# A change to a kernel

A Trainium2 kernel in Tile for eight cores. Each change is traced through the code before it is run; then its result is given, and at the end why.

## The inputs

From the reference program:

~~~python
D_MODEL = 2048
BATCH = 1
SEQ = 512
DEPTH = 1
CHUNK = 64
D_RNN = D_MODEL
LRU_HEADS = 8
LRU_BLOCK = D_RNN // LRU_HEADS
LRU_C = 8.0
CONV_W = 4
D_POOL = D_MODEL // 2
POOL_WINDOWS = (2, 4, 8, 16)
POOL_GROUPS = len(POOL_WINDOWS)
POOL_GW = D_POOL // POOL_GROUPS
N_BRANCH = 2
D_IN = 2 * D_RNN + D_POOL + N_BRANCH * D_MODEL
D_FF = 5632
FFN_CONV_W = 3
N_ADA = 6
EPS = 1e-6
kernel_name = "hybrid_rglru_pool_streaming_trunk"
_drawn_inputs = setup_float32
def setup_float32(seed: int = 0) -> dict:
    key = jax.random.key(0)
    ks = jax.random.split(key, 32)
    L, D = DEPTH, D_MODEL
    f32 = jnp.float32
    def nrm(k, shape, fan_in, mult=1.0):
        return jax.random.normal(k, shape, f32) * (mult * fan_in ** -0.5)
    def small(k, shape, s=0.02):
        return jax.random.normal(k, shape, f32) * s
    u = jax.random.uniform(ks[10], (L, D_RNN), f32, 0.9, 0.999)
    sig = u ** (1.0 / LRU_C)
    lam = jnp.log(sig) - jnp.log1p(-sig)
    return {
        "x": jax.random.normal(ks[0], (BATCH, SEQ, D), f32),
        "c": jax.random.normal(ks[1], (BATCH, D), f32),
        "ada_w": nrm(ks[2], (L, D, N_ADA * D), D, 0.5),
        "ada_b": small(ks[3], (L, N_ADA * D)),
        "norm_mix_g": 1.0 + small(ks[4], (L, D)),
        "w_in": nrm(ks[5], (L, D, D_IN), D),
        "b_in": small(ks[6], (L, D_IN)),
        "conv_w": nrm(ks[7], (L, CONV_W, D_RNN), CONV_W),
        "conv_b": small(ks[8], (L, D_RNN)),
        "lru_wa": nrm(ks[9], (L, LRU_HEADS, LRU_BLOCK, LRU_BLOCK), LRU_BLOCK),
        "lru_ba": small(ks[11], (L, D_RNN)),
        "lru_wx": nrm(ks[12], (L, LRU_HEADS, LRU_BLOCK, LRU_BLOCK), LRU_BLOCK),
        "lru_bx": small(ks[13], (L, D_RNN)),
        "lru_lambda": lam,
        "pool_w": nrm(ks[14], (L, POOL_GROUPS, POOL_GW, POOL_GW), POOL_GW),
        "pool_b": small(ks[15], (L, D_POOL)),
        "pool_scale": 1.0 + small(ks[16], (L, D_POOL), 0.1),
        "proj_a": nrm(ks[17], (L, D_RNN, D), D_RNN),
        "proj_b": nrm(ks[18], (L, D_POOL, D), D_POOL),
        "w_out": nrm(ks[19], (L, D, D), D),
        "norm_ffn_g": 1.0 + small(ks[20], (L, D)),
        "w_up": nrm(ks[21], (L, D, 2 * D_FF), D),
        "ffn_conv_w": nrm(ks[22], (L, FFN_CONV_W, 2 * D_FF), FFN_CONV_W),
        "ffn_conv_b": small(ks[23], (L, 2 * D_FF)),
        "w_down": nrm(ks[24], (L, D_FF, D), D_FF),
        "final_g": 1.0 + small(ks[25], (D,)),
    }
def setup_float32(seed=0):
    import zlib
    import numpy as np
    out = dict(_drawn_inputs(seed))
    spreads = {}
    factors = {'norm_mix_g': 8.0,
     'b_in': 4.934,
     'conv_b': 4.944,
     'lru_wa': 2.674,
     'lru_ba': 45.294,
     'lru_bx': 21.689,
     'pool_b': 22.136,
     'pool_scale': 3.803,
     'norm_ffn_g': 8.0,
     'ffn_conv_b': 8.0,
     'final_g': 2.718}
    for name, (base, spread) in spreads.items():
        noise = np.random.default_rng([zlib.crc32(name.encode()), seed]).standard_normal(out[name].shape)
        drawn = base * np.exp(spread * noise) if base else spread * noise
        out[name] = jnp.asarray(drawn.astype(out[name].dtype))
    for name, factor in factors.items():
        out[name] = (out[name] * factor).astype(out[name].dtype)
    return out
def setup_inputs():
    return {k: jnp.asarray(v).astype(jnp.bfloat16) for k, v in setup_float32(0).items()}
~~~

## The kernel

This version passes the check below.

~~~python
import numpy as np
import ml_dtypes
import concourse.bass as bass
import concourse.tile as tile
from concourse import mybir
AX = ("core_a", "core_b", "hbm")
ACT = mybir.ActivationFunctionType
ALU = mybir.AluOpType
BF = mybir.dt.bfloat16
F32 = mybir.dt.float32
GROUPS = [list(range(8))]
EPS = 1e-6
PE_ = mybir.EngineType.PE
POOL_ = mybir.EngineType.Pool
SP_ = mybir.EngineType.SP
ACT_ = mybir.EngineType.Activation
def input_shard_spec():
    return {
        "conv_w": (None, None, AX),
        "conv_b": (None, AX),
        "lru_wa": (None, AX, None, None),
        "lru_wx": (None, AX, None, None),
        "lru_ba": (None, AX),
        "lru_bx": (None, AX),
        "lru_lambda": (None, AX),
        "proj_a": (None, None, AX),
        "proj_b": (None, None, AX),
        "w_out": (None, None, AX),
        "norm_ffn_g": (None, AX),
        "pool_w": (None, ("core_a", "core_b"), None, "hbm"),
        "pool_b": (None, AX),
        "pool_scale": (None, AX),
        "w_down": (None, AX, None),
    }
def _tables():
    wins = [2, 4, 8, 16]
    pt = np.zeros((8, 128, 24), np.float32)
    for r in range(8):
        w = wins[r // 2]
        for l, lv in enumerate((1, 2, 4, 8)):
            pt[r, :, l] = 1.0 if w > lv else 0.0
        pt[r, :, 4] = 1.0 / w
        for t in range(16):
            pt[r, :, 8 + t] = w / min(t + 1, w)
    sel = np.zeros((128, 8, 128), np.float32)
    for R in range(8):
        for a in range(16):
            for cb in range(8):
                sel[R * 16 + a, cb, a * 8 + cb] = 1.0
    bo = np.zeros((128, 128), np.float32)
    for q in range(128):
        for s in range(128):
            bo[q, s] = 1.0 / 2048 if q // 8 == s // 8 else 0.0
    sel8 = np.zeros((8, 128), np.float32)
    for q in range(128):
        sel8[q % 8, q] = 1.0
    return pt, sel.reshape(128, 1024), bo, sel8
def kernel(tc, ins, outs):
    nc = tc.nc
    out = outs[0]
    pid = nc.partition_id()
    pt_np, sel_np, bo_np, sel8_np = _tables()
    bf = ml_dtypes.bfloat16
    d_pt = nc.inline_tensor(pt_np, name="pooltab")
    d_sel = nc.inline_tensor(sel_np.astype(bf), name="selbig")
    d_bo = nc.inline_tensor(bo_np, name="blockones")
    d_sel8 = nc.inline_tensor(sel8_np, name="sel8")
    d_id = nc.inline_tensor(np.eye(128, dtype=np.float32).astype(bf), name="ident")
    import contextlib
    es = contextlib.ExitStack()
    with es:
        cp = es.enter_context(tc.tile_pool(name="const", bufs=1))
        wp = es.enter_context(tc.tile_pool(name="wts", bufs=1))
        ap_ = es.enter_context(tc.tile_pool(name="acts", bufs=1))
        tp = es.enter_context(tc.tile_pool(name="tmp", bufs=2))
        wq = es.enter_context(tc.tile_pool(name="wq", bufs=9))
        pp = es.enter_context(tc.tile_pool(name="psum", bufs=8, space=bass.MemoryType.PSUM))
        def ps(dt=F32, w=512):
            return pp.tile([128, w], dt, tag="ps", name="ps")
        es.enter_context(tc.manual_schedule(engines={PE_, POOL_, SP_, ACT_}))
        xall = ap_.tile([128, 4, 2048], BF, name="xall", tag="R1")
        xn = [xall[:, t, :] for t in range(4)]
        c16 = cp.tile([16, 128], BF, name="c16")
        nc.sync.dma_start(out=c16[:], in_=ins["c"][0].rearrange("(r p) -> r p", p=128))
        nc.scalar.dma_start(out=xn[0], in_=ins["x"][0, 0:128, :])
        ident = cp.tile([128, 128], BF, name="ident")
        nc.sync.dma_start(out=ident[:], in_=d_id[:, :])
        nc.scalar.dma_start(out=xn[1], in_=ins["x"][0, 128:256, :])
        for t in (2, 3):
            nc.sync.dma_start(out=xn[t], in_=ins["x"][0, t * 128 : (t + 1) * 128, :])
        vg28 = cp.tile([28, 128], BF, name="vg28")
        nc.scalar.dma_start(out=vg28[0:16, :], in_=ins["norm_mix_g"][0].rearrange("(r p) -> r p", p=128))
        nc.scalar.dma_start(
            out=vg28[16:28, :],
            in_=ins["ada_b"][0].rearrange("(s c) -> s c", s=6)[:, bass.ds(pid * 256, 256)].rearrange("s (r p) -> s r p", p=128),
        )
        adav = ins["ada_w"][0].rearrange("(j p) (s c) -> p j s c", p=128, s=6)
        ada = {}
        def hold(dst, src):
            nc.vector.tensor_copy(dst, src)
        def ada_load(sg, split=1, gate=None, pool=None):
            t = (pool or wq).tile([128, 16, 256], BF, name=f"ada{sg}", tag="w8" if pool is None else "R0")
            q = 16 // split
            if gate is not None:
                hold(t[0:1, 0, 0:1], gate)
            for i in range(split):
                nc.sync.dma_start(
                    out=t[:, i * q : (i + 1) * q, :], in_=adav[:, i * q : (i + 1) * q, sg, bass.ds(pid * 256, 256)]
                )
            ada[sg] = t
        ada_load(1, 2)
        ada_load(0, 2)
        v2a = cp.tile([21, 128], BF, name="v2a")
        v2b = cp.tile([8, 128], BF, name="v2b")
        v3 = cp.tile([64, 128], BF, name="v3")
        nc.vector.memset(v3[:], 0.0)
        def rows(v2, eng, r0, n, src):
            eng.dma_start(out=v2[r0 : r0 + n, :], in_=src.rearrange("(r p) -> r p", p=128))
        b_in = ins["b_in"][0]
        nc.gpsimd.dma_start(out=v2a[0:8, :], in_=ins["conv_w"][0].rearrange("k (r p) -> (k r) p", p=128))
        rows(v2a, nc.gpsimd, 8, 2, ins["conv_b"][0])
        nc.gpsimd.dma_start(
            out=v2a[16:20, :],
            in_=b_in[0:4096].rearrange("(s c) -> s c", s=2)[:, bass.ds(pid * 256, 256)].rearrange("s (r p) -> s r p", p=128),
        )
        rows(v2a, nc.gpsimd, 20, 1, b_in[bass.ds(pid * 128 + 4096, 128)])
        rows(v2a, nc.gpsimd, 10, 2, ins["lru_ba"][0])
        rows(v2a, nc.gpsimd, 12, 2, ins["lru_bx"][0])
        rows(v2a, nc.gpsimd, 14, 2, ins["lru_lambda"][0])
        w_in = ins["w_in"][0].rearrange("(j p) c -> p j c", p=128)
        def wload(name, src, ncol, split=1, gate=None):
            t = wq.tile([128, 16, ncol], BF, name=name, tag="w8") if ncol == 256 else ap_.tile([128, 16, ncol], BF, name=name, tag="X")
            q = 16 // split
            for i in range(split):
                if gate is not None and i == split - 1:
                    hold(t[0:1, i * q, 0:1], gate)
                nc.sync.dma_start(out=t[:, i * q : (i + 1) * q, :], in_=src[:, i * q : (i + 1) * q, :])
            return t
        ones8 = cp.tile([8, 128], F32, name="ones8")
        nc.vector.memset(ones8[:], 1.0 / 2048)
        epst = cp.tile([128, 1], F32, name="epst")
        nc.vector.memset(epst[:], EPS)
        onesb = cp.tile([128, 1], BF, name="onesb")
        nc.vector.memset(onesb[:], 1.0)
        cact = cp.tile([16, 128], BF, name="cact")
        nc.scalar.activation(cact[:], c16[:], ACT.Silu)
        identf = cp.tile([128, 128], F32, name="identf")
        nc.vector.tensor_copy(identf[:], ident[:])
        pst = ps(BF)
        nc.tensor.transpose(pst[:, 0:16], cact[:], ident[0:16, 0:16])
        cT = cp.tile([128, 16], BF, name="cT")
        nc.vector.tensor_copy(cT[:], pst[:, 0:16])
        vg = cp.tile([128, 28], F32, name="vg")
        nc.tensor.transpose(pst[:, 16:44], vg28[:], ident[0:28, 0:28])
        nc.vector.tensor_copy(vg[:], pst[:, 16:44])
        hT = ap_.tile([128, 16, 512], BF, name="hT", tag="H")
        sst_ = []
        jnk = ap_.tile([128, 2, 2048], BF, name="jnk", tag="PT")
        def xnorm(t):
            junk = jnk[:, t % 2, :]
            ss = tp.tile([128, 1], F32, name="ssx", bufs=4)
            if t < 2:
                nc.vector.tensor_tensor_reduce(
                    out=junk, in0=xn[t], in1=xn[t], scale=1.0 / 2048, scalar=0.0, op0=ALU.mult, op1=ALU.add, accum_out=ss[:]
                )
            else:
                nc.scalar.activation(junk, xn[t], ACT.Square, scale=float(2048 ** -0.5), accum_out=ss[:])
            sst_.append(ss)
        def xnorm2(t):
            ss = sst_[t]
            rr = tp.tile([128, 1], F32, name="rrx")
            nc.scalar.activation(rr[:], ss[:], ACT.Sqrt, bias=epst[:])
            nc.vector.reciprocal(rr[:], rr[:])
            nc.vector.tensor_scalar(out=xn[t], in0=xn[t], scalar1=rr[:], scalar2=None, op0=ALU.mult)
        def xtrans(t):
            for q in range(4):
                p = ps(BF)
                for i in range(4):
                    j = q * 4 + i
                    nc.tensor.transpose(p[:, i * 128 : (i + 1) * 128], xn[t][:, j * 128 : (j + 1) * 128], ident[:])
                dst = hT[:, q * 4 : q * 4 + 4, t * 128 : (t + 1) * 128]
                src = p[:].rearrange("p (i f) -> p i f", i=4)
                if t >= 2 and q % 2:
                    nc.scalar.copy(dst, src)
                else:
                    nc.vector.tensor_copy(dst, src)
        xnorm(0)
        xnorm2(0)
        xnorm(1)
        xnorm2(1)
        xnorm(2)
        xnorm2(2)
        xnorm(3)
        xnorm2(3)
        xtrans(0)
        xtrans(1)
        def matvec(sg, dst):
            wt = ada[sg]
            p = [ps(), ps()]
            for j in range(16):
                for m in range(2):
                    nc.tensor.matmul(
                        p[m][:, 0:1], lhsT=wt[:, j, m * 128 : (m + 1) * 128], rhs=cT[:, j : j + 1],
                        start=(j == 0), stop=(j == 15),
                    )
            for m in range(2):
                nc.vector.tensor_add(dst[:, m : m + 1], p[m][:, 0:1], vg[:, 16 + 2 * sg + m : 17 + 2 * sg + m])
        modo = cp.tile([128, 6, 2], F32, name="modo")
        matvec(1, modo[:, 0, :])
        xtrans(2)
        matvec(0, modo[:, 1, :])
        xtrans(3)
        modall = ap_.tile([128, 8, 2, 2], F32, name="modall")
        with tc.collective(replica_groups=GROUPS, shared_outs=[modall[:]], sems=1) as cc:
            sm = cc.sems
            inc = cc.remote_dma_broadcast_einops(modall[:], modo[:, 0:2, :], remote_sem=sm[0], repeat="R p s m -> S p R s m")
            cc.wait_inc(sm[0], inc, acquire=[modall[:]])
        nc.gpsimd.dma_start(
            out=v2b[0:4, :],
            in_=b_in[5120:9216].rearrange("(s c) -> s c", s=2)[:, bass.ds(pid * 256, 256)].rearrange("s (r p) -> s r p", p=128),
        )
        rows(v2b, nc.gpsimd, 4, 2, ins["norm_ffn_g"][0])
        rows(v2b, nc.gpsimd, 6, 1, ins["pool_b"][0])
        rows(v2b, nc.gpsimd, 7, 1, ins["pool_scale"][0])
        pwo = wp.tile([128, 2, 128], BF, name="pwo")
        nc.gpsimd.dma_start(out=pwo[:], in_=ins["pool_w"][0, 0].rearrange("(j p) c -> p j c", p=128))
        xo = ap_.tile([128, 4, 256], BF, name="xo", tag="S0")
        nc.gpsimd.dma_start(
            out=xo[:], in_=ins["x"][0].rearrange("(t p) c -> p t c", p=128)[:, :, bass.ds(pid * 256, 256)]
        )
        fcw, fcb = ins["ffn_conv_w"][0], ins["ffn_conv_b"][0].rearrange("(k c) -> k c", k=1)
        for k0, src in ((0, fcw), (3, fcb)):
            nk = src.shape[0]
            for base, off in ((0, 0), (20, 5632)):
                nc.gpsimd.dma_start(
                    out=v3[base + k0 * 5 : base + (k0 + nk) * 5, :],
                    in_=src[:, bass.ds(pid * 704 + off, 640)].rearrange("k (r p) -> k r p", p=128),
                )
            nc.gpsimd.dma_start(
                out=v3[40 + k0 : 40 + k0 + nk, :].rearrange("k (h c) -> k h c", h=2),
                in_=src.rearrange("k (h c) -> k h c", h=2)[:, :, bass.ds(pid * 704 + 640, 64)],
            )
        selbig = cp.tile([128, 8, 128], BF, name="selbig")
        nc.gpsimd.dma_start(out=selbig[:], in_=d_sel[:, :].rearrange("p (c q) -> p c q", c=8))
        bo = cp.tile([128, 128], F32, name="bo")
        nc.gpsimd.dma_start(out=bo[:], in_=d_bo[:, :])
        sel8 = cp.tile([8, 128], F32, name="sel8")
        nc.gpsimd.dma_start(out=sel8[:], in_=d_sel8[:, :])
        fg8 = cp.tile([8, 256], BF, name="fg8")
        nc.gpsimd.dma_start(out=fg8[:], in_=ins["final_g"].rearrange("(r p) -> r p", p=256))
        w_xr = wload("w_xr", w_in[:, :, bass.ds(pid * 256, 256)], 256, split=2, gate=modo[0:1, 1, 0:1])
        wa = wp.tile([128, 2, 256], BF, name="wa")
        nc.sync.dma_start(out=wa[:], in_=ins["lru_wa"][0, 0].rearrange("(j p) c -> p j c", p=128))
        wx = wp.tile([128, 2, 256], BF, name="wx")
        nc.sync.dma_start(out=wx[:], in_=ins["lru_wx"][0, 0].rearrange("(j p) c -> p j c", p=128))
        pooltab = cp.tile([128, 24], F32, name="pooltab")
        nc.sync.dma_start(out=pooltab[:], in_=d_pt[bass.ds(pid, 1), :, :].rearrange("o p f -> (o p) f"))
        w_pl = wload("w_pl", w_in[:, :, bass.ds(pid * 128 + 4096, 128)], 128)
        w_g = wload("w_g", w_in[:, :, bass.ds(pid * 256 + 2048, 256)], 256)
        gs1 = cp.tile([128, 8, 2], F32, name="gs1")
        nc.vector.scalar_tensor_tensor(
            out=gs1[:], in0=modall[:, :, 0, :], scalar=1.0, in1=vg[:, 0:16].rearrange("p (r m) -> p r m", m=2),
            op0=ALU.add, op1=ALU.mult,
        )
        sh1 = modall[:, :, 1, :]
        for j in range(16):
            g1, b1 = gs1[:, j // 2, j % 2 : j % 2 + 1], sh1[:, j // 2, j % 2 : j % 2 + 1]
            if j in (9, 12, 15):
                nc.scalar.activation(hT[:, j, :], hT[:, j, :], ACT.Identity, bias=b1, scale=g1)
            else:
                nc.vector.tensor_scalar(out=hT[:, j, :], in0=hT[:, j, :], scalar1=g1, scalar2=b1, op0=ALU.mult, op1=ALU.add)
        def zt(wt, m):
            p = ps()
            for j in range(16):
                nc.tensor.matmul(
                    p[:], lhsT=wt[:, j, m * 128 : (m + 1) * 128], rhs=hT[:, j, :], start=(j == 0), stop=(j == 15)
                )
            return p
        pv = ps(BF)
        nc.tensor.transpose(pv[:, 0:21], v2a[:], ident[0:21, 0:21])
        va = cp.tile([128, 21], F32, name="va")
        nc.vector.tensor_copy(va[:], pv[:, 0:21])
        vb = cp.tile([128, 8], F32, name="vb")
        wuv = ins["w_up"][0].rearrange("(j p) c -> p j c", p=128)
        w_up = []
        def wup_load(i, gate=None):
            nj = 3 if i < 5 else 1
            t = wq.tile([128, 3, 1408], BF, name=f"w_up{i}", tag="w8")
            if gate is not None:
                hold(t[0:1, 0, 0:1], gate)
            for d0, s0, n in ((0, 0, 704), (768, 5632, 640), (704, 5632 + 640, 64)):
                nc.sync.dma_start(
                    out=t[:, 0:nj, d0 : d0 + n],
                    in_=wuv[:, i * 3 : i * 3 + nj, bass.ds(pid * 704 + s0, n)],
                )
            w_up.append(t)
        xrb = ap_.tile([128, 2, 512], BF, name="xrb", tag="S1")
        def xconv(m):
            p = zt(w_xr, m)
            xs = tp.tile([128, 515], F32, name="xs", tag="g2", bufs=10)
            nc.vector.memset(xs[:, 0:3], 0.0)
            nc.scalar.activation(xs[:, 3:515], p[:], ACT.Identity, bias=va[:, 16 + m : 17 + m])
            xr = tp.tile([128, 512], F32, name="xr", tag="g2", bufs=10)
            nc.vector.tensor_scalar(
                out=xr[:], in0=xs[:, 3:515], scalar1=va[:, 6 + m : 7 + m], scalar2=va[:, 8 + m : 9 + m],
                op0=ALU.mult, op1=ALU.add,
            )
            for k in (2, 1, 0):
                dst = xrb[:, m, :] if k == 0 else xr[:]
                nc.vector.scalar_tensor_tensor(
                    out=dst, in0=xs[:, k : k + 512], scalar=va[:, 2 * k + m : 1 + 2 * k + m], in1=xr[:],
                    op0=ALU.mult, op1=ALU.add,
                )
            return xs
        xs = xconv(0)
        w_ga = wload("w_ga", w_in[:, :, bass.ds(pid * 256 + 5120, 256)], 256, gate=xs[0:1, 3:4])
        xs = xconv(1)
        w_gb = wload("w_gb", w_in[:, :, bass.ds(pid * 256 + 7168, 256)], 256, gate=xs[0:1, 3:4])
        lam = va[:, 14:16]
        nl = cp.tile([128, 2], F32, name="nl")
        nl_a = cp.tile([128, 2], F32, name="nl_a")
        nc.scalar.activation(nl_a[:], lam, ACT.Abs)
        nc.scalar.activation(nl_a[:], nl_a[:], ACT.Exp, scale=-1.0)
        nc.vector.tensor_scalar_add(nl_a[:], nl_a[:], 1.0)
        nc.scalar.activation(nl_a[:], nl_a[:], ACT.Ln)
        nc.vector.tensor_scalar_min(nl[:], lam, 0.0)
        nc.vector.tensor_sub(nl[:], nl[:], nl_a[:])
        nl4 = cp.tile([128, 2], F32, name="nl4")
        nl8 = cp.tile([128, 2], F32, name="nl8")
        nln4 = cp.tile([128, 2], F32, name="nln4")
        nc.vector.tensor_scalar_mul(nl4[:], nl[:], 4.0)
        nc.vector.tensor_scalar_mul(nl8[:], nl[:], 8.0)
        nc.vector.tensor_scalar_mul(nln4[:], nl[:], -4.0)
        hb = cp.tile([128, 4], F32, name="hb")
        nc.vector.tensor_scalar_mul(hb[:], va[:, 10:14], 0.5)
        p = zt(w_pl, 0)
        xp = tp.tile([128, 528], F32, name="xp", tag="g2", bufs=10)
        xq = tp.tile([128, 528], F32, name="xq", tag="g2", bufs=10)
        x0 = tp.tile([128, 512], F32, name="x0", tag="g2", bufs=10)
        nc.vector.memset(xp[:, 0:16], 0.0)
        nc.vector.memset(xq[:, 0:16], 0.0)
        nc.scalar.activation(xp[:, 16:528], p[:], ACT.Identity, bias=va[:, 20:21])
        nc.scalar.activation(x0[:], p[:], ACT.Identity, bias=va[:, 20:21])
        ada_load(2, gate=x0[0:1, 0:1])
        a, b = xp, xq
        for l, lv in enumerate((1, 2, 4, 8)):
            nc.vector.scalar_tensor_tensor(
                out=b[:, 16:528], in0=a[:, 16 - lv : 528 - lv], scalar=pooltab[:, l : l + 1], in1=a[:, 16:528],
                op0=ALU.mult, op1=ALU.add,
            )
            a, b = b, a
        nc.vector.tensor_mul(a[:, 16:32], a[:, 16:32], pooltab[:, 8:24])
        pm = tp.tile([128, 512], BF, name="pm", tag="g2", bufs=10)
        nc.vector.scalar_tensor_tensor(
            out=pm[:], in0=a[:, 16:528], scalar=pooltab[:, 4:5], in1=x0[:], op0=ALU.mult, op1=ALU.subtract
        )
        ya_all = ap_.tile([128, 8, 2, 512], BF, name="ya_all", tag="R0")
        p_all = ap_.tile([128, 8, 512], BF, name="p_all", tag="PA")
        yb = ap_.tile([128, 8, 512], BF, name="yb", tag="X")
        with tc.collective(replica_groups=GROUPS, shared_outs=[ya_all[:], p_all[:], yb[:]], sems=3) as cc:
            sm = cc.sems
            inc = cc.remote_dma_broadcast_einops(p_all[:], pm[:], remote_sem=sm[1], repeat="R p t -> S p R t")
            cc.wait_inc(sm[1], inc, acquire=[p_all[:]])
            p2 = ap_.tile([128, 2, 512], BF, name="p2")
            lg = []
            for m in range(2):
                pr = ps()
                for k in range(2):
                    nc.tensor.matmul(pr[:], lhsT=wa[:, k, m * 128 : (m + 1) * 128], rhs=xrb[:, k, :], start=(k == 0), stop=(k == 1))
                pi = ps()
                for k in range(2):
                    nc.tensor.matmul(pi[:], lhsT=wx[:, k, m * 128 : (m + 1) * 128], rhs=xrb[:, k, :], start=(k == 0), stop=(k == 1))
                lg.append((pr, pi))
            hts = []
            lt = []
            for m in range(2):
                pr, pi = lg[m]
                rt = tp.tile([128, 512], F32, name="rt", tag="g2", bufs=10)
                it = tp.tile([128, 512], F32, name="it", tag="g2", bufs=10)
                nc.scalar.activation(rt[:], pr[:], ACT.Tanh, bias=hb[:, m : m + 1], scale=0.5)
                nc.scalar.activation(it[:], pi[:], ACT.Tanh, bias=hb[:, 2 + m : 3 + m], scale=0.5)
                if m == 0:
                    ada_load(4, gate=it[0:1, 0:1])
                    nc.sync.dma_start(out=p2[:], in_=p_all[:, bass.ds((pid // 2) * 2, 2), :])
                else:
                    w_pbt = wq.tile([128, 8, 256], BF, name="w_pb", tag="w8")
                    w_pb = w_pbt[:]
                    hold(w_pb[0:1, 0, 0:1], it[0:1, 0:1])
                    nc.sync.dma_start(out=w_pb, in_=ins["proj_b"][0].rearrange("(j p) c -> p j c", p=128))
                    w_pa = wload("w_pa", ins["proj_a"][0].rearrange("(j p) c -> p j c", p=128), 256)
                at = tp.tile([128, 512], F32, name="at", tag="g2", bufs=10)
                e2 = tp.tile([128, 512], F32, name="e2", tag="g2", bufs=10)
                nc.scalar.activation(at[:], rt[:], ACT.Exp, scale=nl4[:, m : m + 1], bias=nl4[:, m : m + 1])
                nc.scalar.activation(e2[:], rt[:], ACT.Exp, scale=nl8[:, m : m + 1], bias=nl8[:, m : m + 1])
                nc.scalar.activation(rt[:], rt[:], ACT.Tanh, scale=nln4[:, m : m + 1], bias=nln4[:, m : m + 1])
                nc.vector.scalar_tensor_tensor(out=e2[:], in0=e2[:], scalar=1.0, in1=rt[:], op0=ALU.add, op1=ALU.mult)
                nc.vector.scalar_tensor_tensor(out=it[:], in0=it[:], scalar=1.0, in1=xrb[:, m, :], op0=ALU.add, op1=ALU.mult)
                lt.append((at, e2, it))
            for at, e2, it in lt:
                nc.scalar.activation(e2[:], e2[:], ACT.Sqrt, scale=0.25)
                nc.vector.tensor_mul(it[:], it[:], e2[:])
                ht = tp.tile([128, 512], F32, name="ht", tag="g2", bufs=10)
                nc.vector.tensor_tensor_scan(out=ht[:], data0=at[:], data1=it[:], initial=0.0, op0=ALU.mult, op1=ALU.add)
                hts.append(ht)
            gl = ap_.tile([128, 2, 512], BF, name="gl", tag="S2")
            ya = ap_.tile([128, 2, 512], BF, name="ya", tag="S3")
            for m in range(2):
                p = zt(w_g, m)
                nc.scalar.activation(gl[:, m, :], p[:], ACT.Gelu_apprx_tanh, bias=va[:, 18 + m : 19 + m])
            for m in range(2):
                nc.vector.tensor_mul(ya[:, m, :], hts[m][:], gl[:, m, :])
            inc = cc.remote_dma_broadcast_einops(ya_all[:], ya[:], remote_sem=sm[0], repeat="R p m t -> S p R m t")
            cc.wait_inc(sm[0], inc, acquire=[ya_all[:]])
            pv = ps(BF)
            nc.tensor.transpose(pv[:, 0:8], v2b[:], ident[0:8, 0:8])
            nc.vector.tensor_copy(vb[:], pv[:, 0:8])
            hg = cp.tile([128, 4], F32, name="hg")
            nc.vector.tensor_scalar_mul(hg[:], vb[:, 0:4], 0.5)
            ga = ap_.tile([128, 2, 512], BF, name="ga")
            gb = ap_.tile([128, 2, 512], BF, name="gb")
            def gate(i, wt, gt):
                for m in range(2):
                    p = zt(wt, m)
                    nc.scalar.activation(gt[:, m, :], p[:], ACT.Tanh, bias=hg[:, 2 * i + m : 2 * i + m + 1], scale=0.5)
            xoT = ap_.tile([128, 2, 512], BF, name="xoT")
            for m in range(2):
                p = ps(BF)
                for t in range(4):
                    nc.tensor.transpose(p[:, t * 128 : (t + 1) * 128], xo[:, t, m * 128 : (m + 1) * 128], ident[:])
                nc.vector.tensor_copy(xoT[:, m, :], p[:])
            gate(0, w_ga, ga)
            w_o = wload("w_o", ins["w_out"][0].rearrange("(j p) c -> p j c", p=128), 256, gate=ga[0:1, 1, 0:1])
            ada_load(3)
            pbs = cp.tile([128, 1], F32, name="pbs")
            nc.vector.tensor_mul(pbs[:], vb[:, 6:7], vb[:, 7:8])
            p = ps()
            for k in range(2):
                nc.tensor.matmul(p[:], lhsT=pwo[:, k, :], rhs=p2[:, k, :], start=(k == 0), stop=(k == 1))
            ybo = tp.tile([128, 512], BF, name="ybo", tag="g2", bufs=10)
            nc.vector.tensor_scalar(out=ybo[:], in0=p[:], scalar1=vb[:, 7:8], scalar2=pbs[:], op0=ALU.mult, op1=ALU.add)
            inc = cc.remote_dma_broadcast_einops(yb[:], ybo[:], remote_sem=sm[2], repeat="R p t -> S p R t")
            cc.wait_inc(sm[2], inc, acquire=[yb[:]])
        mgA = ap_.tile([128, 2, 8, 2, 256], BF, name="mgA", tag="R1")
        mgh = [mgA[:, 0], mgA[:, 1]]
        x2A = ap_.tile([128, 8, 2, 288], BF, name="x2A", tag="PT")
        x2B = ap_.tile([128, 8, 2, 256], BF, name="x2B", tag="PA")
        x2h = [x2A[:, :, :, 0:256], x2B[:]]
        sst = ap_.tile([8, 2, 256], F32, name="sst", tag="S0")
        ssh = [sst[:, h, :] for h in range(2)]
        m_sh2 = ap_.tile([128, 8, 2], F32, name="m_sh2")
        m_gt2 = ap_.tile([128, 8, 2], F32, name="m_gt2")
        col3 = tc.collective(
            replica_groups=GROUPS,
            shared_outs=[mgA[:], x2h[0], x2B[:], ssh[0], ssh[1], m_sh2[:], m_gt2[:]],
            sems=8,
        )
        cc = col3.__enter__()
        sm = cc.sems
        gate(1, w_gb, gb)
        wup_load(0)
        matvec(2, modo[:, 2, :])
        matvec(4, modo[:, 3, :])
        mc = cp.tile([128, 2], F32, name="mc")
        nc.vector.tensor_scalar_mul(mc[:], modo[:, 2, :], 0.5)
        gs2 = cp.tile([128, 2], F32, name="gs2")
        nc.vector.scalar_tensor_tensor(
            out=gs2[:], in0=modo[:, 3, :], scalar=1.0, in1=vb[:, 4:6], op0=ALU.add, op1=ALU.mult
        )
        x2b = ap_.tile([128, 2, 512], BF, name="x2b", tag="S3")
        rbt = ap_.tile([128, 2, 256], F32, name="rbt", tag="S1")
        rbs = [rbt[:, h, :] for h in range(2)]
        def wd_load(i):
            t = wq.tile([128, 2, 2048], BF, name=f"w_d{i}", tag="w8")
            nc.sync.dma_start(
                out=t[:, 0, :] if i == 2 else t[:],
                in_=ins["w_down"][0, 512:640, :] if i == 2
                else ins["w_down"][0, i * 256 : (i + 1) * 256, :].rearrange("(j p) c -> p j c", p=128),
            )
            if i == 2:
                nc.sync.dma_start(out=t[0:64, 1, :], in_=ins["w_down"][0, 640:704, :])
            return t
        for h in range(2):
            mg = tp.tile([128, 2, 256], BF, name="mg", tag="g2", bufs=10)
            hs = slice(h * 256, (h + 1) * 256)
            for m in range(2):
                pb = ps()
                for j in range(8):
                    nc.tensor.matmul(pb[:, 0:256], lhsT=w_pb[:, j, m * 128 : (m + 1) * 128], rhs=yb[:, j, hs], start=(j == 0), stop=(j == 7))
                tb = tp.tile([128, 256], F32, name="tb", tag="g2", bufs=10)
                nc.vector.scalar_tensor_tensor(out=tb[:], in0=gb[:, m, hs], scalar=1.0, in1=pb[:, 0:256], op0=ALU.add, op1=ALU.mult)
                if m == 0 and h == 1:
                    wup_load(1, tb[0:1, 0:1])
                pa = ps()
                for j in range(16):
                    nc.tensor.matmul(
                        pa[:, 0:256], lhsT=w_pa[:, j, m * 128 : (m + 1) * 128], rhs=ya_all[:, j // 2, j % 2, hs],
                        start=(j == 0), stop=(j == 15),
                    )
                ta = tp.tile([128, 256], F32, name="ta", tag="g2", bufs=10)
                nc.vector.scalar_tensor_tensor(out=ta[:], in0=ga[:, m, hs], scalar=1.0, in1=pa[:, 0:256], op0=ALU.add, op1=ALU.mult)
                nc.vector.tensor_add(mg[:, m, :], ta[:], tb[:])
            inc = cc.remote_dma_broadcast_einops(mgh[h], mg[:], remote_sem=sm[h], repeat="R p m t -> S p R m t")
            cc.wait_inc(sm[h], inc, acquire=[mgh[h]])
            if h == 0:
                matvec(3, modo[:, 4, :])
                inc = cc.remote_dma_broadcast_einops(m_sh2[:], modo[:, 4, :], remote_sem=sm[6], repeat="R p f -> S p R f")
                cc.wait_inc(sm[6], inc, acquire=[m_sh2[:]])
                for c in range(2):
                    nc.vector.tensor_copy(x2A[:, :, :, 256 + c], m_sh2[:])
        def wout(h, mid=None):
            hs = slice(h * 256, (h + 1) * 256)
            x2g = tp.tile([128, 2, 256], BF, name="x2g", tag="g2", bufs=10)
            x2s = tp.tile([128, 2, 256], BF, name="x2s", tag="g2", bufs=10)
            for m in range(2):
                p = ps()
                for j in range(16):
                    nc.tensor.matmul(
                        p[:, 0:256], lhsT=w_o[:, j, m * 128 : (m + 1) * 128], rhs=mgh[h][:, j // 2, j % 2, :],
                        start=(j == 0), stop=(j == 15),
                    )
                nc.vector.scalar_tensor_tensor(
                    out=x2b[:, m, hs], in0=p[:, 0:256], scalar=mc[:, m : m + 1], in1=xoT[:, m, hs], op0=ALU.mult, op1=ALU.add
                )
                nc.vector.tensor_scalar(
                    out=x2g[:, m, :], in0=x2b[:, m, hs], scalar1=gs2[:, m : m + 1], scalar2=None, op0=ALU.mult
                )
                nc.scalar.activation(x2s[:, m, :], x2b[:, m, hs], ACT.Square)
                if m == 0 and mid is not None:
                    mid()
            inc = cc.remote_dma_broadcast_einops(x2h[h], x2g[:], remote_sem=sm[2 + h], repeat="R p m t -> S p R m t")
            cc.wait_inc(sm[2 + h], inc, acquire=[x2h[h]])
            return x2s
        def sumsq(h, x2s):
            p = ps()
            for m in range(2):
                nc.tensor.matmul(p[0:1, 0:256], lhsT=onesb[:], rhs=x2s[:, m, :], start=(m == 0), stop=(m == 1))
            ssr = tp.tile([1, 256], F32, name="ssr", tag="g2", bufs=10)
            nc.vector.tensor_copy(ssr[:], p[0:1, 0:256])
            if h == 0:
                wup_load(2, ssr[0:1, 0:1])
            else:
                wup_load(3, ssr[0:1, 0:1])
                wup_load(4)
                wup_load(5)
            inc2 = cc.remote_dma_broadcast_einops(ssh[h], ssr[:], remote_sem=sm[4 + h], repeat="R p f -> S (R p) f")
            cc.wait_inc(sm[4 + h], inc2, acquire=[ssh[h]])
        def rstd(h):
            p = ps()
            nc.tensor.matmul(p[:, 0:256], lhsT=ones8[:], rhs=ssh[h], start=True, stop=True)
            nc.scalar.activation(rbs[h], p[:, 0:256], ACT.Sqrt, bias=epst[:])
            nc.vector.reciprocal(rbs[h], rbs[h])
        xsA = wout(0)
        xsB = wout(1, lambda: sumsq(0, xsA))
        vf = cp.tile([128, 64], F32, name="vf")
        p = ps(BF)
        nc.tensor.transpose(p[:, 0:64], v3[:], ident[0:64, 0:64])
        nc.vector.tensor_copy(vf[:], p[:, 0:64])
        vw = cp.tile([128, 4, 11], F32, name="vw")
        nc.vector.tensor_copy(vw[:, :, 0:5], vf[:, 0:20].rearrange("p (k i) -> p k i", i=5))
        nc.vector.tensor_copy(vw[:, :, 5:10], vf[:, 20:40].rearrange("p (k i) -> p k i", i=5))
        nc.vector.tensor_copy(vw[:, :, 10], vf[:, 40:44])
        sumw = cp.tile([128, 11], F32, name="sumw")
        nc.vector.tensor_add(sumw[:], vw[:, 0, :], vw[:, 1, :])
        nc.vector.tensor_add(sumw[:], sumw[:], vw[:, 2, :])
        cbB = cp.tile([128, 11], F32, name="cbB")
        hal = cp.tile([128, 11, 2], F32, name="hal")
        u = ap_.tile([128, 6, 512], BF, name="u", tag="X")
        gt2b = cp.tile([128, 256], F32, name="gt2b")
        fgb = cp.tile([128, 256], F32, name="fgb")
        ov = out[0].rearrange("(t k) d -> t (k d)", t=4).rearrange("t (r q f) -> q t r f", r=8, q=128)
        def up_w(i, j):
            if i < 5:
                return w_up[j // 3][:, j % 3, i * 128 : (i + 1) * 128]
            if i < 10:
                return w_up[j // 3][:, j % 3, 768 + (i - 5) * 128 : 768 + (i - 4) * 128]
            return w_up[j // 3][:, j % 3, 640:768]
        def up_mm(p, i, h, j):
            n = 258 if h == 0 else 256
            xt = x2A if h == 0 else x2B
            nc.tensor.matmul(p[:, 0:n], lhsT=up_w(i, j), rhs=xt[:, j // 2, j % 2, 0:n], start=(j == 0), stop=(j == 15))
        def up_st(p, i, h):
            st = tp.tile([128, 258], F32, name="sup", tag="g2", bufs=10)
            if h == 0:
                nc.vector.tensor_scalar(out=st[:, 0:2], in0=p[:, 256:258], scalar1=-1.0, scalar2=None, op0=ALU.mult)
                nc.vector.scalar_tensor_tensor(
                    out=cbB[:, i : i + 1], in0=p[:, 256:257], scalar=sumw[:, i : i + 1], in1=vw[:, 3, i : i + 1],
                    op0=ALU.mult, op1=ALU.add,
                )
            else:
                nc.vector.tensor_copy(st[:, 0:2], hal[:, i, :])
            nc.vector.tensor_mul(st[:, 2:258], p[:, 0:256], rbs[h])
            if h == 0:
                nc.scalar.copy(hal[:, i, :], st[:, 256:258])
            return st
        def up_ev(p, i, h, st=None):
            if st is None:
                st = up_st(p, i, h)
            y = tp.tile([128, 256], F32, name="ycv", tag="g2", bufs=10)
            nc.scalar.activation(y[:], st[:, 2:258], ACT.Identity, bias=cbB[:, i : i + 1], scale=vw[:, 2, i : i + 1])
            for k in (1, 0):
                nc.vector.scalar_tensor_tensor(
                    out=y[:], in0=st[:, k : k + 256], scalar=vw[:, k, i : i + 1], in1=y[:], op0=ALU.mult, op1=ALU.add
                )
            return y
        def up(i, h):
            p = ps()
            for j in range(16):
                up_mm(p, i, h, j)
            return up_ev(p, i, h)
        def up_pair(i, h, pp2=None):
            hs = slice(h * 256, (h + 1) * 256)
            if pp2 is not None:
                y = up_ev(None, i, h, pp2[0])
            else:
                y = up(i, h) if i < 5 else up(10, h)
            sl = tp.tile([128, 256], F32, name="sl", tag="g2", bufs=10)
            if i < 5:
                nc.scalar.activation(sl[:], y[:], ACT.Silu)
                yl = up(5 + i, h) if pp2 is None else up_ev(None, 5 + i, h, pp2[1])
                nc.vector.tensor_mul(u[:, i, hs], sl[:], yl[:])
            else:
                nc.scalar.activation(sl[0:64, :], y[0:64, :], ACT.Silu)
                nc.vector.tensor_mul(u[0:64, 5, hs], sl[0:64, :], y[64:128, :])
        grp = [(ps(), ps()) for _ in range(3)]
        for j0 in range(0, 16, 3):
            if j0 == 3:
                sumsq(1, xsB)
            if j0 == 6:
                rstd(0)
            if j0 == 9:
                rstd(1)
            for i in range(3):
                for k in range(2):
                    for j in range(j0, min(j0 + 3, 16)):
                        up_mm(grp[i][k], i + 5 * k, 0, j)
        ada_load(5, pool=ap_, gate=rbs[1][0:1, 0:1])
        w_d = [wd_load(i) for i in range(3)]
        sts = [(up_st(grp[i][0], i, 0), up_st(grp[i][1], i + 5, 0)) for i in range(3)]
        for i in range(3):
            up_pair(i, 0, sts[i])
        up_pair(3, 0)
        x2n = ap_.tile([128, 4, 256], BF, name="x2n", tag="S2")
        for t2 in range(2):
            p = ps(BF)
            for t in (2 * t2, 2 * t2 + 1):
                for m in range(2):
                    c0 = (t % 2) * 256 + m * 128
                    nc.tensor.transpose(p[:, c0 : c0 + 128], x2b[:, m, t * 128 : (t + 1) * 128], ident[:])
            nc.scalar.copy(x2n[:, 2 * t2 : 2 * t2 + 2, :], p[:].rearrange("p (t c) -> p t c", t=2))
        up_pair(4, 0)
        up_pair(5, 0)
        matvec(5, modo[:, 5, :])
        inc = cc.remote_dma_broadcast_einops(m_gt2[:], modo[:, 5, :], remote_sem=sm[7], repeat="R p f -> S p R f")
        cc.wait_inc(sm[7], inc, acquire=[m_gt2[:]])
        col3.__exit__(None, None, None)
        x2r = ap_.tile([128, 4, 256], BF, name="x2r")
        rs_all = ap_.tile([128, 4, 2048], BF, name="rs_all", tag="R0")
        fin = ap_.tile([128, 4, 8, 256], BF, name="fin", tag="R1")
        with tc.collective(replica_groups=GROUPS, shared_outs=[x2r[:], rs_all[:], fin[:]], sems=16) as cc:
            sm = cc.sems
            parts = ap_.tile([128, 2, 2048], BF, name="parts", tag="PT")
            def down_mm(pn, t, n, i):
                kp = 128 if i < 5 else 64
                nc.tensor.matmul(
                    pn[:], lhsT=u[0:kp, i, t * 128 : (t + 1) * 128], rhs=w_d[i // 2][0:kp, i % 2, n * 512 : (n + 1) * 512],
                    start=(i == 0), stop=(i == 5),
                )
            def evac(part, n, pn):
                if n % 2:
                    nc.scalar.copy(part[:, n * 512 : (n + 1) * 512], pn[:])
                else:
                    nc.vector.tensor_copy(part[:, n * 512 : (n + 1) * 512], pn[:])
            def rs_send(part, t, c0, c1, sem):
                inc = cc.remote_dma_broadcast_einops(
                    rs_all[:, t, c0:c1], part[:, c0:c1], remote_sem=sem, rearrange="R (S a) f -> S (R a) f"
                )
                cc.wait_inc(sem, inc, acquire=[rs_all[:, t, c0:c1]])
            def down(t):
                pn = [ps() for _ in range(4)]
                for i in range(6):
                    for n in range(4):
                        down_mm(pn[n], t, n, i)
                part = parts[:, t % 2, :]
                for n in range(4):
                    evac(part, n, pn[n])
                rs_send(part, t, 0, 2048, sm[1 + t])
            def rsum(t, cbs, p):
                for cb in cbs:
                    nc.tensor.matmul(
                        p[:, 0:256], lhsT=selbig[:, cb, :], rhs=rs_all[:, t, cb * 256 : (cb + 1) * 256],
                        start=(cb == 0), stop=(cb == 7),
                    )
            def fnorm1(t, p):
                y = tp.tile([128, 256], F32, name="yfin", tag="g2", bufs=10)
                nc.vector.tensor_mul(y[:], p[:, 0:256], gt2b[:])
                nc.vector.tensor_add(y[:], y[:], x2r[:, t, :])
                jk = tp.tile([128, 256], F32, name="jk", tag="g2", bufs=10)
                ss = tp.tile([128, 1], F32, name="ssf")
                nc.scalar.activation(jk[:], y[:], ACT.Square, accum_out=ss[:])
                return y, ss
            def fnorm2(t, y, ss):
                p2 = ps()
                nc.tensor.matmul(p2[:, 0:1], lhsT=bo[:], rhs=ss[:], start=True, stop=True)
                rr = tp.tile([128, 1], F32, name="rrf")
                nc.scalar.activation(rr[:], p2[:, 0:1], ACT.Sqrt, bias=epst[:])
                nc.vector.reciprocal(rr[:], rr[:])
                yo = tp.tile([128, 256], BF, name="yo", tag="g2", bufs=10)
                nc.vector.scalar_tensor_tensor(out=yo[:], in0=y[:], scalar=rr[:], in1=fgb[:], op0=ALU.mult, op1=ALU.mult)
                inc = cc.remote_dma_broadcast_einops(fin[:, t, :, :], yo[:], remote_sem=sm[9 + t], repeat="R q f -> S q R f")
                cc.wait_inc(sm[9 + t], inc, acquire=[fin[:, t, :, :]])
                nc.sync.dma_start(out=ov[:, t], in_=fin[:, t])
            inc = cc.remote_dma_broadcast_einops(x2r[:], x2n[:], remote_sem=sm[0], rearrange="R (S a) t f -> S (a R) t f")
            cc.wait_inc(sm[0], inc, acquire=[x2r[:]])
            gtr = cp.tile([8, 256], F32, name="gtr")
            fg8f = tp.tile([8, 256], F32, name="fg8f", tag="g2", bufs=10)
            nc.vector.tensor_copy(fg8f[:], fg8[:])
            up_pair(0, 1)
            p = ps()
            for m in range(2):
                nc.tensor.transpose(p[0:8, m * 128 : (m + 1) * 128], m_gt2[:, :, m], identf[:])
            nc.vector.tensor_copy(gtr[:], p[0:8, 0:256])
            up_pair(1, 1)
            down(0)
            down(1)
            p = ps()
            nc.tensor.matmul(p[:, 0:256], lhsT=sel8[:], rhs=gtr[:], start=True, stop=True)
            nc.tensor.matmul(p[:, 256:512], lhsT=sel8[:], rhs=fg8f[:], start=True, stop=True)
            nc.vector.tensor_copy(gt2b[:], p[:, 0:256])
            nc.vector.tensor_copy(fgb[:], p[:, 256:512])
            up_pair(2, 1)
            p = ps()
            rsum(0, range(8), p)
            f0 = fnorm1(0, p)
            up_pair(3, 1)
            fnorm2(0, *f0)
            p = ps()
            rsum(1, range(8), p)
            f1 = fnorm1(1, p)
            up_pair(4, 1)
            fnorm2(1, *f1)
            up_pair(5, 1)
            dum = cp.tile([128, 1], F32, name="dum")
            nc.scalar.activation(dum[:], epst[:], ACT.Sqrt)
            down(2)
            part = parts[:, 1, :]
            for n in range(4):
                if n < 3:
                    pn = ps()
                    for i in range(6):
                        down_mm(pn, 3, n, i)
                    (nc.scalar.copy if n == 1 else nc.vector.tensor_copy)(part[:, n * 512 : (n + 1) * 512], pn[:])
                    rs_send(part, 3, n * 512, (n + 1) * 512, sm[4 + n])
                else:
                    for q in range(2):
                        pn = ps()
                        c0 = 1536 + q * 256
                        for i in range(6):
                            kp = 128 if i < 5 else 64
                            nc.tensor.matmul(
                                pn[:, 0:256], lhsT=u[0:kp, i, 384:512], rhs=w_d[i // 2][0:kp, i % 2, c0 : c0 + 256],
                                start=(i == 0), stop=(i == 5),
                            )
                        (nc.vector.tensor_copy if q else nc.scalar.copy)(part[:, c0 : c0 + 256], pn[:, 0:256])
                        rs_send(part, 3, c0, c0 + 256, sm[7 + q])
                if n == 1:
                    p = ps()
                    rsum(2, range(8), p)
                    f2 = fnorm1(2, p)
                if n == 2:
                    fnorm2(2, *f2)
            p = ps()
            rsum(3, range(8), p)
            f3 = fnorm1(3, p)
            fnorm2(3, *f3)
~~~

## The check

Each version is built for the chip and then run in the instruction-level simulator with its race detector on. The run must end, and the outputs must be finite and agree with the reference within bounds. A version can fail by a data race, a semaphore race, a deadlock, NaN or inf, wrong values, a read of memory that it has not written, or a refusal by the build. The simulator fills memory that was never written with NaN and refuses most reads of bytes that still belong to an earlier tile. Tile gives a tile its slot at its first write; tiles of one tag take their slots in the order in which the code first writes them, while other ready work may be reordered; a deadlock over slots is found when the kernel is built. The race detector takes semaphore waits and drains, with what follows from them, as order. Queue order serves between TensorE's matmuls and transposes, except in the row-tile case below; on another engine it does not order a compute instruction's write after an earlier compute instruction's read, whatever the distance. It also counts as data races, when nothing orders them, two engines on one PSUM bank and 32-partition quadrant, reads included; two matmuls from different row tiles of one tiling mode into one bank and quadrant; and two Pool instructions in which different Q7 cores both read or both write the same 16 partitions, the cores being counted from each operand's start partition. A wait on an engine's compute instruction covers its earlier compute instructions. Most reads of SBUF or PSUM bytes last written under another tensor's name are refused, padding included.

## Change 1, to the kernel above

~~~diff
--- before.py
+++ after.py
@@ -654,11 +654,11 @@
         cc.wait_inc(sm[7], inc, acquire=[m_gt2[:]])
         col3.__exit__(None, None, None)
         x2r = ap_.tile([128, 4, 256], BF, name="x2r")
-        rs_all = ap_.tile([128, 4, 2048], BF, name="rs_all", tag="R0")
+        rs_all = ap_.tile([128, 4, 256], BF, name="rs_all", tag="PT")
+        parts = ap_.tile([128, 4, 2048], BF, name="parts", tag="R0")
         fin = ap_.tile([128, 4, 8, 256], BF, name="fin", tag="R1")
-        with tc.collective(replica_groups=GROUPS, shared_outs=[x2r[:], rs_all[:], fin[:]], sems=16) as cc:
+        with tc.collective(replica_groups=GROUPS, shared_outs=[x2r[:], rs_all[:], fin[:]], shared_ins=[parts[:]], sems=16) as cc:
             sm = cc.sems
-            parts = ap_.tile([128, 2, 2048], BF, name="parts", tag="PT")
             def down_mm(pn, t, n, i):
                 kp = 128 if i < 5 else 64
                 nc.tensor.matmul(
@@ -670,29 +670,23 @@
                     nc.scalar.copy(part[:, n * 512 : (n + 1) * 512], pn[:])
                 else:
                     nc.vector.tensor_copy(part[:, n * 512 : (n + 1) * 512], pn[:])
-            def rs_send(part, t, c0, c1, sem):
+            def rs_send(part, t, sem):
                 inc = cc.remote_dma_broadcast_einops(
-                    rs_all[:, t, c0:c1], part[:, c0:c1], remote_sem=sem, rearrange="R (S a) f -> S (R a) f"
-                )
-                cc.wait_inc(sem, inc, acquire=[rs_all[:, t, c0:c1]])
+                    rs_all[:, t, :], part, remote_sem=sem, reduce="R (S a) (c f) -> S (a c) f", op=ALU.add, sizes={"c": 8},
+                )
+                cc.wait_inc(sem, inc, acquire=[rs_all[:, t, :]], acquire_for_writing=[part])
             def down(t):
                 pn = [ps() for _ in range(4)]
                 for i in range(6):
                     for n in range(4):
                         down_mm(pn[n], t, n, i)
-                part = parts[:, t % 2, :]
+                part = parts[:, t, :]
                 for n in range(4):
                     evac(part, n, pn[n])
-                rs_send(part, t, 0, 2048, sm[1 + t])
-            def rsum(t, cbs, p):
-                for cb in cbs:
-                    nc.tensor.matmul(
-                        p[:, 0:256], lhsT=selbig[:, cb, :], rhs=rs_all[:, t, cb * 256 : (cb + 1) * 256],
-                        start=(cb == 0), stop=(cb == 7),
-                    )
-            def fnorm1(t, p):
+                rs_send(part, t, sm[1 + t])
+            def fnorm1(t):
                 y = tp.tile([128, 256], F32, name="yfin", tag="g2", bufs=10)
-                nc.vector.tensor_mul(y[:], p[:, 0:256], gt2b[:])
+                nc.vector.tensor_mul(y[:], rs_all[:, t, :], gt2b[:])
                 nc.vector.tensor_add(y[:], y[:], x2r[:, t, :])
                 jk = tp.tile([128, 256], F32, name="jk", tag="g2", bufs=10)
                 ss = tp.tile([128, 1], F32, name="ssf")
@@ -728,28 +722,23 @@
             nc.vector.tensor_copy(gt2b[:], p[:, 0:256])
             nc.vector.tensor_copy(fgb[:], p[:, 256:512])
             up_pair(2, 1)
-            p = ps()
-            rsum(0, range(8), p)
-            f0 = fnorm1(0, p)
+            f0 = fnorm1(0)
             up_pair(3, 1)
             fnorm2(0, *f0)
-            p = ps()
-            rsum(1, range(8), p)
-            f1 = fnorm1(1, p)
+            f1 = fnorm1(1)
             up_pair(4, 1)
             fnorm2(1, *f1)
             up_pair(5, 1)
             dum = cp.tile([128, 1], F32, name="dum")
             nc.scalar.activation(dum[:], epst[:], ACT.Sqrt)
             down(2)
-            part = parts[:, 1, :]
+            part = parts[:, 3, :]
             for n in range(4):
                 if n < 3:
                     pn = ps()
                     for i in range(6):
                         down_mm(pn, 3, n, i)
                     (nc.scalar.copy if n == 1 else nc.vector.tensor_copy)(part[:, n * 512 : (n + 1) * 512], pn[:])
-                    rs_send(part, 3, n * 512, (n + 1) * 512, sm[4 + n])
                 else:
                     for q in range(2):
                         pn = ps()
@@ -761,14 +750,10 @@
                                 start=(i == 0), stop=(i == 5),
                             )
                         (nc.vector.tensor_copy if q else nc.scalar.copy)(part[:, c0 : c0 + 256], pn[:, 0:256])
-                        rs_send(part, 3, c0, c0 + 256, sm[7 + q])
                 if n == 1:
-                    p = ps()
-                    rsum(2, range(8), p)
-                    f2 = fnorm1(2, p)
+                    f2 = fnorm1(2)
                 if n == 2:
                     fnorm2(2, *f2)
-            p = ps()
-            rsum(3, range(8), p)
-            f3 = fnorm1(3, p)
+            rs_send(part, 3, sm[4])
+            f3 = fnorm1(3)
             fnorm2(3, *f3)
~~~

### Trace

1. The hunks in order.
 - Allocation: `rs_all` shrinks to `[128, 4, 256]` BF and moves from tag R0 to PT. `parts` grows to `[128, 4, 2048]` BF, moves from PT to R0, and is declared before the collective as `shared_ins`.
 - `rs_send`: the `rearrange` that kept all eight ranks' rows becomes a `reduce` with `op=ALU.add, sizes={"c": 8}`. The wait gains `acquire_for_writing=[part]`.
 - `down`: the part index changes from `t % 2` to `t`. `rsum` is removed.
 - `fnorm1` loses its PSUM argument and multiplies `rs_all[:, t, :]` by `gt2b`.
 - Callers: four `ps()` and `rsum` pairs go. The tail uses `parts[:, 3, :]`. Five partial sends become one on `sm[4]`.

2. Bytes and slots. Tag PT held `jnk` at 2·2048·2 = 8192 bytes, `x2A` at 8·2·288·2 = 9216 and `parts` at 8192. It now holds `rs_all` at 4·256·2 = 2048, so its maximum stays 9216. Tag R0 held `ada5` at 8192, `ya_all` at 16384 and `rs_all` at 16384. The new `parts` is 4·2048·2 = 16384, so its maximum stays as well. SBUF use does not grow.

3. Slot turnover in PT. Could peers write `rs_all` while `x2A` is still being read? The readers of `x2A` are the `up_mm` calls with h == 0, the last of them inside `up_pair(5, 0)`. That call comes before `col3.__exit__`. Listing `rs_all` in `shared_outs` puts the handover at the new collective, as `fin` does over `mgA` in R1. From `up_pair(0, 1)` on, only `x2B` is read, and it lives in PA. No later code needs PT for an older tile, so no slot cycle appears.

4. Slot turnover in R0. The earlier tiles are `ada2.. ` in the `w8` tag (not R0), then `ya_all`, then `ada5`. The last reader of `ada5` is `matvec(5, modo[:, 5, :])`, before the exit of `col3`. `ya_all` is read by the `pa` matmuls before `ada5` is loaded. The first local writes to `parts` are the `evac` calls of `down(0)`, so the local order is kept.

5. Does the layout of the reduction match the removed selection matrix? The old receive put rank R's row a at partition R·16 + a. `sel[R * 16 + a, cb, a * 8 + cb] = 1.0` then summed over R into partition a·8 + cb, columns 0 to 255. In the new pattern, source partition S·16 + a and column c·256 + f go to `(a c) f`, which is partition a·8 + c, column f, and R vanishes under add. For a = 0, c = 0 the target is partition 0. For a = 7, c = 3 it is 59, and for a = 15, c = 7 it is 127. The shapes are 16·8 = 128 partitions by 2048/8 = 256 columns, the shape of `rs_all[:, t, :]`.

6. Do the neighbours use the same order? `gt2b` comes from `sel8[q % 8, q]`, so partition q carries column block q % 8. `x2r` arrives as `S (a R) t f`, again a·8 + block. `bo` averages groups of q // 8, the eight blocks of one token. All three agree with step 5.

7. Is every byte of `parts` written before it is sent? For t = 0, 1 and 2, `evac` writes n = 0 to 3 at 512 columns each, 2048 in all, and `rs_send` follows. For t = 3, n = 0, 1 and 2 write columns 0 to 1535. The q loop then writes 1536 to 1791 and 1792 to 2047, and only afterwards comes `rs_send(part, 3, sm[4])`. VectorE and ScalarE share this work, and the send depends on the tile, so both sets of writes precede it.

8. Are the four part slices reused? With the old `t % 2`, t = 2 overwrote slice 0. Now t = 0, 1, 2 and 3 have slices of their own, so no second write meets a peer's pending read. `acquire_for_writing=[part]` returns each slice after the peers have read it, which also covers release at the end.

9. Semaphores. `x2r` uses `sm[0]`. The reductions use `sm[1]`, `sm[2]`, `sm[3]` and `sm[4]`. The `fin` sends use `sm[9]` to `sm[12]`. Each has one operation and one wait with the returned `inc`. The removed partial sends take their own waits on `sm[5]`, `sm[7]` and `sm[8]` with them, and those indices go idle, leaving no wait without an increment.

10. How does a core know that all eight peers' `parts` slices are written when the sum runs? The lines that would show this are inside the collective call and are not printed. The Trainium skill's DMA page says that two accumulates in flight on the same bytes lose additions, so a plain set of eight pushes would be wrong and would also need a zeroed `rs_all`. No memset of `rs_all` exists. The declared `shared_ins` and the return of `part` for writing instead fit a destination that gathers all eight sources and writes once. Nothing printed contradicts that, though nothing proves it. `parts` is declared before it is written, just as `shared_outs` tiles are. Whether that is accepted remains the open point.

11. Is the reduction legal and precise enough? The same DMA page lists inline add in the SDMA datapath. The `rs_all` and `part` dtypes are both BF, so no cast is asked for. A bf16 result adds one rounding to partial sums already rounded to bf16. After the final norm the output is bf16 as well, so the added error is of the same size. A builder objection to bf16 accumulation on this path cannot be excluded from the printed lines.

12. The new operand in `fnorm1`: `nc.vector.tensor_mul(y[:], rs_all[:, t, :], gt2b[:])` has two SBUF inputs, both starting at partition 0, bf16 and fp32, with an fp32 output. That is legal for VectorE and in one quadrant. `rs_all` is acquired by the wait in `rs_send` before the read: `fnorm1(0)` follows `down(0)`, `fnorm1(2)` follows `down(2)`, and `fnorm1(3)` follows the last send. `gt2b` is written before `fnorm1(0)` in the code.

13. Could the removed blocks disturb slots or order? Four PSUM tiles fewer are drawn from eight slots, and the remaining ones keep their order. `g2` allocations in `fnorm1` are unchanged. `selbig` is loaded and never read, which harms nothing. Every core runs the same sequence: x2r, t = 0, t = 1, fin 0, fin 1, t = 2, fin 2, t = 3, fin 3. No core waits for a send that a peer places after its own wait.

14. Weighing. Layout, slots, byte counts, semaphores and operand rules all close. The riskiest access is the remote read of `parts` by the reduction. The closing line is `cc.wait_inc(sem, inc, acquire=[rs_all[:, t, :]], acquire_for_writing=[part])` together with `shared_ins=[parts[:]]`, subject to the unseen handshake. A build refusal or a race in that handshake is the main remaining risk. The forecast is that the version should pass.

Verdict before the run: it passes the check (chance of passing: 62 in 100).

### Result

The version failed with a data race.

~~~text
concourse.bass_interp.WorkerRaceCondition: Worker process crashed during simulation: 1 (exit code 1), 2 (exit code 1), 3 (exit code 1), 6 (exit code 1), 7 (exit code 1), 8 (exit code 1)
Worker 1 raised bass_rust.RaceCondition: Multi-core race on parts_1517: prior op issued by core 0, current op issued by core 5 (detected on core 0)
READ(parts_1517) without proper synchronization with prior op WRITE(parts_1517) which is core 0 DVE instruction #227, but this READ is only synchronized with core 0 DVE instructions through #182.
Prior Instruction I-1660 : DVE TensorCopy wait:S[PE_88]>=860 out=[dt.bfloat16@parts_1517_set:[[8192, 128], [1, 512]]] in=[dt.float32@ps_1632_set:[[512, 128], [1, 512]]]  update:S[DVE_88]++1 layer=timed_kernel
Current Instruction I-1664 :  PL RemoteDMABroadcastHostgenTriggerAnt wait:S[Activation_88]>=83 out=[dt.bfloat16@rs_all_1516_set:[[1024, 128], [1, 256]]] in=[dt.bfloat16@parts_1517_set:[[8192, 128], [1, 2048]]] contiguous_bytes=512 remote_sem=106 remote_sem_name=collective_5_88 local_sem_update=SyncUpdate(sync_type='semaphore', id=137, ant_name='DMAHOSTGEN1_88', update_mode='sem-add-imm', update_value=16, update_reg=None) src_stride_d=4194304 src_stride_i=262144 src_stride_j=512 dst_stride_s=0 dst_stride_i=2097152 dst_stride_j=262144 dim_i=16 dim_j=8 dst_shared=False cce=1 cce_dtype=6 replica_g [cut]
Prior Instruction Traceback:
File "kernel.py", line 717, in kernel
down(0)
File "kernel.py", line 685, in down
evac(part, n, pn[n])
File "kernel.py", line 672, in evac
nc.vector.tensor_copy(part[:, n * 512 : (n + 1) * 512], pn[:])
Current Instruction Traceback:
File "kernel.py", line 717, in kernel
~~~

## Trying a fix

Core 5's reduce trigger I-1664 reads core 0's `parts` while core 0's DVE copy I-1660, instruction #227 from `evac` in `down(0)`, is ordered only through #182. The current traceback is cut. The change's `reduce=` in `rs_send` turned a push into a pull. Its wait on `Activation_88` is core 5's own; nothing carries a peer's `evac` to it. `shared_ins=[parts[:]]` precedes those writes, and `wait_inc` on the 64 reads only guards rewriting. All four calls share this gap, ScalarE copies included. Step 10 left it open. A repair that keeps `reduce=` must tell every reader that all eight slices are written, and hold Pool until then. `rs_send` is the common place: a token read from all eight column blocks is pushed on `sm[5 + t]` and awaited with `block_collective=True`.

~~~diff
--- before.py
+++ after.py
@@ -658,5 +658,7 @@
         parts = ap_.tile([128, 4, 2048], BF, name="parts", tag="R0")
         fin = ap_.tile([128, 4, 8, 256], BF, name="fin", tag="R1")
-        with tc.collective(replica_groups=GROUPS, shared_outs=[x2r[:], rs_all[:], fin[:]], shared_ins=[parts[:]], sems=16) as cc:
+        rdy = ap_.tile([128, 4, 8, 8], F32, name="rdy", tag="S0")
+        tok = ap_.tile([128, 4, 8], F32, name="tok", tag="S3")
+        with tc.collective(replica_groups=GROUPS, shared_outs=[x2r[:], rs_all[:], fin[:], rdy[:]], shared_ins=[parts[:]], sems=16) as cc:
             sm = cc.sems
             def down_mm(pn, t, n, i):
@@ -672,4 +674,7 @@
                     nc.vector.tensor_copy(part[:, n * 512 : (n + 1) * 512], pn[:])
             def rs_send(part, t, sem):
+                nc.vector.tensor_copy(tok[:, t, :], part.rearrange("p (c f) -> p c f", c=8)[:, :, 0])
+                inc = cc.remote_dma_broadcast_einops(rdy[:, t, :, :], tok[:, t, :], remote_sem=sm[5 + t], repeat="R p f -> S p R f")
+                cc.wait_inc(sm[5 + t], inc, acquire=[rdy[:, t, :, :]], block_collective=True)
                 inc = cc.remote_dma_broadcast_einops(
                     rs_all[:, t, :], part, remote_sem=sem, reduce="R (S a) (c f) -> S (a c) f", op=ALU.add, sizes={"c": 8},
~~~

The token copy touches a column from every `evac`, so its push follows both engines' writes, and the blocking wait puts every pull after eight such pushes. Indices 5 to 8 are idle. `rdy` takes 1024 bytes in S0 and `tok` 128 in S3, both under the 2048 of `sst` and `x2b`. All cores keep one order, so no cycle arises. Left over are a refusal of the blocking form, the never-read `rdy`, and bf16 summing error; a pass is more likely than not. Chance of passing: 80 in 100.

The patched version passed the check.

The run confirms that the pushed token and the Pool wait order each pull after the peers' `evac` writes; the patched version was not run on a chip. The patch cures the fault. It gives up the overlap of Pool's later sends with that wait, and adds one token copy and one token broadcast for each of the four slices. "Only guards rewriting" is too narrow: `acquire=[rs_all[:, t, :]]` also holds later reads of `rs_all`. `rs_send` holds the only `reduce=` call.

## Why change 1 failed

A settled fact about the tools decides: with `reduce=` each receiver reads the peers' sources. Before the change each core pushed its own `part` with `rearrange`, so local dependencies sufficed.

A chip is open to the same fault: the overview page of the Trainium skill calls unsynchronised access to the same memory a real hazard between one core's engines, the same holds between cores here, and a core ahead would add a slower peer's stale slot.

The trace in hindsight. Step 10 asked the right question, then closed it with "Nothing printed contradicts that, though nothing proves it". It supposed a handshake inside the call. The failing version had no exchange between a peer's `evac` and the pull, and its declarations mark `parts` only as something that peers read. The patched version adds that exchange.

Step 7, "both sets of writes precede it", holds for the core's own slice alone. Step 8's protection concerns rewriting, and does not show that a first read is ready.

Step 12 credits the `remote_sem` wait with the arrival of `rs_all`. That semaphore counts peers' reads of this core's source; the pull's own completion is likely the `DMAHOSTGEN1_88` update. Step 14 rightly named the remote read of `parts` as the riskiest access, but took that same wait as the line that closes it, although it orders nothing before the pull. Step 9 left out one idle index: the removed sends used `sm[4]` to `sm[8]`, so `sm[6]` goes idle as well.

To carry over. For every broadcast with `reduce=`, find what tells each core that every peer has written its source before the pull; the wait after the pull does not order those writes before it.
